# A change to a kernel

A Trainium2 kernel in raw Bass. Each change is traced through the code before it is run; then its result is given, and at the end why.

## The reference

~~~python
import math
import jax, jax.numpy as jnp
from jax import lax
import numpy as np
D_MODEL = 1024
BATCH = 1
SEQ = 256
DEPTH = 1
D_MIX = D_MODEL
ATT_HEADS = 8
HEAD_DIM = 64
D_ATT = ATT_HEADS * HEAD_DIM
CONV_GROUPS = 8
D_CONV = D_MIX - D_ATT
CONV_WIDTH = 31
Q_BLOCK = 128
N_EXPERTS = 32
TOP_K = 4
D_FF = 1024
SWIGLU_LIMIT = 7.0
SWIGLU_ALPHA = 1.702
RMS_EPS = 1e-6
LN_EPS = 1e-5
MASK_VALUE = -1e30
D_IN = 3 * D_ATT + ATT_HEADS + 2 * D_CONV
kernel_name = "hybrid_fox_conformer_moe_layer"
def rmsnorm(x, g):
    xf = x.astype(jnp.float32)
    y = xf * lax.rsqrt(jnp.mean(xf * xf, axis=-1, keepdims=True) + RMS_EPS)
    return (y * g.astype(jnp.float32)).astype(x.dtype)
def layernorm(x, g, b):
    xf = x.astype(jnp.float32)
    mu = jnp.mean(xf, axis=-1, keepdims=True)
    var = jnp.mean(jnp.square(xf - mu), axis=-1, keepdims=True)
    y = (xf - mu) * lax.rsqrt(var + LN_EPS)
    return (y * g.astype(jnp.float32) + b.astype(jnp.float32)).astype(x.dtype)
def forgetting_attention(q, k, v, log_f):
    B, H, T, Dh = q.shape
    scale = 1.0 / math.sqrt(Dh)
    c = lax.cumsum(log_f, axis=2)
    k_pos = jnp.arange(T)
    n_blocks = T // Q_BLOCK
    def one_block(i):
        start = i * Q_BLOCK
        q_blk = lax.dynamic_slice_in_dim(q, start, Q_BLOCK, axis=2)
        c_blk = lax.dynamic_slice_in_dim(c, start, Q_BLOCK, axis=2)
        s = jnp.einsum('bhqd,bhkd->bhqk', q_blk, k).astype(jnp.float32) * scale
        s = s + c_blk[..., :, None] - c[..., None, :]
        q_pos = start + jnp.arange(Q_BLOCK)
        causal = k_pos[None, :] <= q_pos[:, None]
        s = jnp.where(causal, s, MASK_VALUE)
        p = jax.nn.softmax(s, axis=-1).astype(v.dtype)
        return jnp.einsum('bhqk,bhkd->bhqd', p, v)
    o = lax.map(one_block, jnp.arange(n_blocks))
    o = jnp.transpose(o, (1, 0, 3, 2, 4))
    return o.reshape(B, T, H * Dh)
def conformer_conv(glu_in, w_dw, b_dw, ln_g, ln_b):
    a, g = jnp.split(glu_in, 2, axis=-1)
    u = a * jax.nn.sigmoid(g)
    y = lax.conv_general_dilated(
        u, w_dw[:, None, :], window_strides=(1,),
        padding=[(CONV_WIDTH - 1, 0)],
        dimension_numbers=('NWC', 'WIO', 'NWC'),
        feature_group_count=D_CONV) + b_dw
    y = layernorm(y, ln_g, ln_b)
    return jax.nn.silu(y)
def moe_ffn(x, w_router, b_router, w_gu, b_gu, w_down, b_down):
    logits = (x @ w_router + b_router).astype(jnp.float32)
    top_vals, top_idx = lax.top_k(logits, TOP_K)
    top_w = jax.nn.softmax(top_vals, axis=-1)
    gates = jnp.sum(jax.nn.one_hot(top_idx, N_EXPERTS, dtype=jnp.float32)
                    * top_w[..., None], axis=1).astype(x.dtype)
    def expert(acc, params):
        wgu_e, bgu_e, wd_e, bd_e, gate_e = params
        h = x @ wgu_e + bgu_e
        hg, hu = h[:, :D_FF], h[:, D_FF:]
        hg = jnp.minimum(hg, SWIGLU_LIMIT)
        hu = jnp.clip(hu, -SWIGLU_LIMIT, SWIGLU_LIMIT)
        act = (hu + 1.0) * (hg * jax.nn.sigmoid(SWIGLU_ALPHA * hg))
        y = act @ wd_e + bd_e
        return acc + gate_e[:, None] * y, None
    acc0 = jnp.zeros_like(x)
    out, _ = lax.scan(expert, acc0, (w_gu, b_gu, w_down, b_down, gates.T))
    return out
def setup_inputs(seed: int = 0) -> dict:
    key = jax.random.key(seed)
    ks = jax.random.split(key, 20)
    f32 = jnp.float32
    nrm = lambda k, shape, s: jax.random.normal(k, shape, f32) * s
    return {
        "x": nrm(ks[0], (BATCH, SEQ, D_MODEL), 1.0),
        "norm_mix_g": 1.0 + nrm(ks[1], (D_MODEL,), 0.02),
        "w_in": nrm(ks[2], (D_MODEL, D_IN), D_MODEL ** -0.5),
        "b_f": jax.random.uniform(ks[3], (ATT_HEADS,), f32, 1.0, 5.0),
        "b_glu": nrm(ks[4], (2 * D_CONV,), 0.02),
        "w_dw": nrm(ks[5], (CONV_WIDTH, D_CONV), CONV_WIDTH ** -0.5),
        "b_dw": nrm(ks[6], (D_CONV,), 0.02),
        "ln_g": 1.0 + nrm(ks[7], (D_CONV,), 0.02),
        "ln_b": nrm(ks[8], (D_CONV,), 0.02),
        "w_out": nrm(ks[9], (D_MIX, D_MODEL), D_MIX ** -0.5),
        "norm_ffn_g": 1.0 + nrm(ks[10], (D_MODEL,), 0.02),
        "w_router": nrm(ks[11], (D_MODEL, N_EXPERTS), D_MODEL ** -0.5),
        "b_router": nrm(ks[12], (N_EXPERTS,), 0.01),
        "w_gu": nrm(ks[13], (N_EXPERTS, D_MODEL, 2 * D_FF), D_MODEL ** -0.5),
        "b_gu": nrm(ks[14], (N_EXPERTS, 2 * D_FF), 0.02),
        "w_down": nrm(ks[15], (N_EXPERTS, D_FF, D_MODEL), D_FF ** -0.5),
        "b_down": nrm(ks[16], (N_EXPERTS, D_MODEL), 0.02),
        "norm_final_g": 1.0 + nrm(ks[17], (D_MODEL,), 0.02),
    }
def reference(x, norm_mix_g, w_in, b_f, b_glu, w_dw, b_dw, ln_g, ln_b, w_out,
              norm_ffn_g, w_router, b_router, w_gu, b_gu, w_down, b_down,
              norm_final_g):
    B, T, D = x.shape
    h = x
    for _ in range(DEPTH):
        xn = rmsnorm(h, norm_mix_g)
        proj = xn @ w_in
        o0 = 0
        q = proj[..., o0:o0 + D_ATT]; o0 += D_ATT
        k = proj[..., o0:o0 + D_ATT]; o0 += D_ATT
        v = proj[..., o0:o0 + D_ATT]; o0 += D_ATT
        f_logit = proj[..., o0:o0 + ATT_HEADS]; o0 += ATT_HEADS
        glu_in = proj[..., o0:o0 + 2 * D_CONV] + b_glu
        heads = lambda t: jnp.transpose(t.reshape(B, T, ATT_HEADS, HEAD_DIM), (0, 2, 1, 3))
        log_f = jax.nn.log_sigmoid((f_logit + b_f).astype(jnp.float32))
        log_f = jnp.transpose(log_f, (0, 2, 1))
        att_o = forgetting_attention(heads(q), heads(k), heads(v), log_f)
        conv_o = conformer_conv(glu_in, w_dw, b_dw, ln_g, ln_b)
        mixed = jnp.concatenate([att_o, conv_o], axis=-1)
        h = h + mixed @ w_out
        hn = rmsnorm(h, norm_ffn_g).reshape(B * T, D)
        h = h + moe_ffn(hn, w_router, b_router, w_gu, b_gu, w_down, b_down).reshape(B, T, D)
    return rmsnorm(h, norm_final_g)
_drawn_inputs = setup_inputs
def setup_inputs(seed=0):
    import zlib
    import numpy as np
    out = dict(_drawn_inputs(seed))
    spreads = {}
    factors = {'b_gu': 5.555, 'b_down': 6.379, 'norm_final_g': 2.869}
    for name, (base, spread) in spreads.items():
        noise = np.random.default_rng([zlib.crc32(name.encode()), seed]).standard_normal(out[name].shape)
        drawn = base * np.exp(spread * noise) if base else spread * noise
        out[name] = __import__('jax').numpy.asarray(drawn.astype(out[name].dtype))
    for name, factor in factors.items():
        out[name] = (out[name] * factor).astype(out[name].dtype)
    return out
~~~

## The kernel

This version passes the check below. Parts that the changes do not touch are left out, as marked.

~~~python
from contextlib import ExitStack
import concourse.bass as bass
import numpy as np
from concourse import mybir
F32 = mybir.dt.float32
BF16 = mybir.dt.bfloat16
I32 = mybir.dt.int32
U32 = mybir.dt.uint32
ALU = mybir.AluOpType
ACT = mybir.ActivationFunctionType
AX = mybir.AxisListType
P = 128
# ... lines 13 to 16 left out
RMS_EPS = 1e-6
# ... lines 18 to 21 left out
CAP = 64
def hybrid_layer(nc, x, norm_mix_g, w_in, b_f, b_glu, w_dw, b_dw, ln_g, ln_b, w_out, norm_ffn_g,
                 w_router, b_router, w_gu, b_gu, w_down, b_down, norm_final_g, out):
    _, SEQ, D = x.shape
    HEADS = b_f.shape[0]
    D_CONV = b_dw.shape[0]
    D_ATT = D - D_CONV
    DH = D_ATT // HEADS
    TAPS = w_dw.shape[0]
    E = w_router.shape[1]
    D_FF = w_down.shape[1]
    TB = SEQ // P
    KB = D // P
    CB = D_CONV // P
    FB = D_FF // P
    HALF = D // 2
# ... lines 38 to 50 left out
    LOOP_FROM = E % UNROLL
# ... lines 52 to 61 left out
    with ExitStack() as ctx:
        def sb(name, shape, dt):
            return ctx.enter_context(nc.sbuf_tensor(name, shape, dt))
        def sem(name):
            return ctx.enter_context(nc.semaphore(name))
# ... lines 67 to 70 left out
        region_m = sb("region_m", [P, 4224], F32)
        CONV_Y, T1_PARTS = 2176, 1536
        x_sb = region_q[:, :].rearrange("p (t d) -> p t d", t=TB)
        q_aug = region_q[:, :].rearrange("p (h t) -> p h t", h=HEADS)
        hn = region_q[:, :].rearrange("p (t d) -> p t d", t=TB)
        gate_h, sig_h, up_h = (region_q[:, 512 * n:512 * (n + 1)] for n in range(3))
        result = hn
        xn = region_k[:, :].rearrange("p (t d) -> p t d", t=TB)
        k_aug = region_k[:, :].rearrange("p (h t) -> p h t", h=HEADS)
        h_t = region_k[:, :].rearrange("p (k t) -> p k t", k=KB)
# ... lines 81 to 84 left out
        act_t_flat, y_sb, scatter_flat = (region_x[:, 512 * n:512 * (n + 1)] for n in (1, 2, 3))
        act_t = act_t_flat.rearrange("p (j n) -> p j n", j=4)
        scatter_sb = scatter_flat.rearrange("p (j n) -> p j n", j=4)
# ... lines 88 to 96 left out
        final_gain = region_m[:, CONV_Y + 1024:CONV_Y + 2048]
# ... lines 98 to 107 left out
        ident = sb("ident", [P, P], F32)
# ... lines 109 to 120 left out
        wr_sb = sb("wr_sb", [P, KB, E], F32)
        br_row = sb("br_row", [P, E], F32)
        stat = sb("stat", [P, 16], F32)
        spare = sb("spare", [P, 3 * SEQ], F32)
        ln_s = spare[:, SEQ:3 * SEQ].rearrange("p (n t) -> p n t", n=2)
        logits_t = spare[0:E, 0:SEQ]
# ... lines 127 to 130 left out
        logits = sb("logits", [P, TB, E], F32)
# ... lines 132 to 143 left out
        select = sb("select", [P, TB, CAP], BF16)
        weighted = sb("weighted", [P, TB, 3 * CAP], F32)
        resid = ctx.enter_context(nc.psum_tensor("resid", [P, TB, D], F32))
        work = ctx.enter_context(nc.psum_tensor("work", [P, 4, 512], F32))
        GATE_BANK, UP_BANK, TURN_BANK, OUT_BANK = range(4)
# ... lines 149 to 152 left out
        x_again_in, bdown_in, decay_in, result_out = sem("x_again_in"), sem("bdown_in"), sem("decay_in"), sem("result_out")
# ... lines 154 to 163 left out
        ln_step, normed, swish_sig, conv_ready = sem("ln_step"), sem("normed"), sem("swish_sig"), sem("conv_ready")
        scores_done, max_step, max_ready, exp_done, sum_step, probs_ready = sem("scores_done"), sem("max_step"), sem("max_ready"), sem("exp_done"), sem("sum_step"), sem("probs_ready")
        probs_turned, probs_t_ready, att_done, att_copied = sem("probs_turned"), sem("probs_t_ready"), sem("att_done"), sem("att_copied")
        conv_added, h_done, h_copied, h_squared, h_mean, h_root, h_scale = sem("conv_added"), sem("h_done"), sem("h_copied"), sem("h_squared"), sem("h_mean"), sem("h_root"), sem("h_scale")
        h1_copied, h_turned, ht_ready = sem("h1_copied"), sem("h_turned"), sem("ht_ready")
        part_act, part_dve, part_pool = sem("part_act"), sem("part_dve"), sem("part_pool")
        logits_done, logits_t_ready, logits_turned = sem("logits_done"), sem("logits_t_ready"), sem("logits_turned")
        top_step, top_diff, top_exp, gates_ready, chosen_ready = sem("top_step"), sem("top_diff"), sem("top_exp"), sem("gates_ready"), sem("chosen_ready")
        places_done, gates_turned, gates_t_ready, place_ready, over_ready = sem("places_done"), sem("gates_turned"), sem("gates_t_ready"), sem("place_ready"), sem("over_ready")
        select_ready, gathered, tok_t_ready = sem("select_ready"), sem("gathered"), sem("tok_t_ready")
        weighted_ready, weighted_turned, scatter_ready = sem("weighted_ready"), sem("weighted_turned"), sem("scatter_ready")
        gate_clamped, up_clamped, sig_ready, glu_ready, act_ready = sem("gate_clamped"), sem("up_clamped"), sem("sig_ready"), sem("glu_ready"), sem("act_ready")
        act_turned, act_t_ready, y_ready, scattered = sem("act_turned"), sem("act_t_ready"), sem("y_ready"), sem("scattered")
# ... lines 177 to 184 stand in the diff
            s = first_slot(name)
            view = ring[:, s * SLOT:(s + 2) * SLOT]
            return view.rearrange("p (k n) -> p k n", k=4 if name.startswith("out") else KB)
        def chunk(s):
# ... lines 189 to 191 left out
        def experts(eng, one, peel=0):
            first = LOOP_FROM + peel
            for e in range(first):
                one(e, e, 0)
            with eng.Fori(0, LOOPS - peel // UNROLL) as turn:
                for u in range(UNROLL):
                    one(turn * UNROLL + (first + u), first + u, turn)
        def extras(eng, one):
            eng.wait_ge(over_ready, 1)
            total = eng.value_load(over_all[0:1, 0:1], min_val=0, max_val=E)
            with eng.If(total > 0):
                with eng.Fori(0, E) as e:
                    more = eng.value_load(over[0:1, 0, bass.ds(e, 1)], min_val=0, max_val=1)
                    before = eng.value_load(over[0:1, 1, bass.ds(e, 1)], min_val=0, max_val=E)
                    with eng.If(more > 0):
                        with eng.Fori(0, SEQ // CAP - 1) as r:
                            one(e, r + 1, before * (SEQ // CAP - 1) + r)
            return total
        block = ctx.enter_context(nc.Block())
        @block.sync
        def _(sp):
            for t in range(TB):
                sp.dma_start(x_sb[:, t, :], x[0, t * P:(t + 1) * P, :]).then_inc(x_in[t], 16)
            at = 0
            for vec, n in ((norm_mix_g, KB), (b_glu, 2 * CB), (b_dw, CB), (ln_g, CB), (ln_b, CB), (norm_ffn_g, KB)):
                sp.dma_start(vec_rows[at:at + n, :], vec.rearrange("(a p) -> a p", p=P)).then_inc(vecs_in, 16)
                at += n
            sp.dma_start(dw_rows, w_dw).then_inc(dw_in, 16)
            for name in PIECES:
                s = first_slot(name)
                if name.startswith("out"):
                    first = D_ATT if name == "out_conv" else 0
                    src = w_out[first:first + HALF, :].rearrange("(k p) n -> p k n", p=P)
# ... lines 225 to 227 left out
                sp.dma_start(piece(name), src).then_inc(slot_full[s], 16)
                if name == "glu_g":
                    src = b_gu.rearrange("(e g) (u h n) -> g u e h n", g=2, u=2, h=2)
                    for part in range(3):
                        for g in range(2):
                            for u in range(2):
                                c = (2 * g + u) * HALF
                                sp.dma_start(bgu_raw[32 * part:32 * part + 32, c:c + HALF], src[g, u]).then_inc(bgu_in, 16)
            released = {"glu_a": (proj_done, 5), "glu_g": (proj_done, 5), "q": (proj_done, 7), "k": (proj_done, 9),
                        "v": (proj_done, 11), "out_conv": (conv_added, 1), "out_att": (h_done, 3)}
            last_use = {ROWS_SLOT: ((vecs_turned, 1),), DECAY_SLOT: ((decay_in, 32), (count_ready, 1)),
                        BGU_SLOT: ((bgu_cast, 4),), X_SLOT: ((x_added, 1),), SLOTS - 1: ((logits_done, TB),)}
            def load_chunk(e, i, s):
                if i < UP_CHUNKS:
                    sp.dma_start(chunk(s), w_gu[e, i * P:(i + 1) * P, :]).then_inc(slot_full[s], 16)
                else:
                    j = 2 * (i - UP_CHUNKS)
                    src = w_down[e, j * P:(j + 2) * P, :].rearrange("(b p) n -> p b n", p=P)
                    sp.dma_start(chunk(s).rearrange("p (b n) -> p b n", b=2), src).then_inc(slot_full[s], 16)
            def expert(e, k, turn):
                for i in range(CHUNKS):
                    number = CHUNKS * k + i
                    if number >= SLOTS:
                        sp.wait_ge(slots_used, turn * (UNROLL * CHUNKS) + number - SLOTS + 1)
                    elif number in last_use:
                        for used in last_use[number]:
                            sp.wait_ge(*used)
                    elif number >= FIRST_PIECE:
                        sp.wait_ge(*released[PIECES[(number - FIRST_PIECE) // 2]])
                    load_chunk(e, i, slot_of(k, i))
            experts(sp, expert, peel=UNROLL)
            def extra(e, r, o):
                sp.wait_ge(slots_used, o * CHUNKS + CHUNKS * E)
# ... lines 261 to 270 stand in the diff
            pool.wait_ge(ident_step, 1)
            nc.gpsimd.affine_select(out=ident[:, :], in_=ident[:, :], compare_op=ALU.not_equal, fill=1.0,
                                    base=0, pattern=[[-1, P]], channel_multiplier=1).then_inc(ident_ready, 1)
            nc.gpsimd.memset(u_pad[:, :, 0:PAD], 0.0).then_inc(pads_ready, 1)
# ... lines 275 to 288 left out
            nc.gpsimd.iota(count_i, pattern=[[1, SEQ]], base=1, channel_multiplier=0).then_inc(count_step, 1)
# ... lines 290 to 305 left out
            def glu(c):
                pool.wait_ge(proj_copied, c + 2)
                nc.gpsimd.tensor_tensor(u_pad[:, c, PAD:PAD + SEQ], u_pad[:, c, PAD:PAD + SEQ], conv_y[:, c, :], ALU.mult)\
# ... lines 309 to 329 left out
            def third_part(t):
                pool.wait_ge(part_act, 2 * t + 2)
                nc.gpsimd.tensor_tensor(hn_parts[t][:, 2, :], hn[:, t, :], hn_parts[t][:, 1, :], ALU.subtract).then_inc(part_pool, 1)
# ... lines 333 to 337 left out
        def _(act):
            act.dma_start(wf_sb[:, :, :], w_in[:, F_COL:F_COL + HEADS].rearrange("(k p) n -> p k n", p=P)).then_inc(wf_in, 16)
            act.dma_start(bf_col[:, :], b_f.rearrange("(a b) -> a b", b=1)).then_inc(bf_in, 16)
            def mean_square(src, junk, into, done):
                nc.scalar.activation(junk, src, ACT.Square, accum_out=into).then_inc(done, 1)
            act.wait_ge(ident_ready, 1)
            nc.scalar.activation(stat[:, 15:16], ident[:, 0:1], ACT.Sqrt)
            for t in range(TB):
# ... lines 346 to 348 left out
                nc.scalar.activation(stat[:, 4 + t:5 + t], stat[:, 2 + t:3 + t], ACT.Sqrt).then_inc(x_root, 1)
            act.wait_ge(vecs_turned, 1)
            nc.scalar.activation(cols[:, :], work[:, 3, 0:36], ACT.Copy).then_inc(cols_ready, 1)
            nc.scalar.activation(dw_cols[:, :, :], work[:, 3, 64:64 + 32 * CB].rearrange("p (c j) -> p c j", c=CB)[:, :, 0:TAPS],
                                 ACT.Copy).then_inc(cols_ready, 1)
            act.dma_start(wr_sb[:, :, :], w_router.rearrange("(k p) n -> p k n", p=P)).then_inc(router_in, 16)
            act.dma_start(br_row[:, :], b_router.partition_broadcast(P)).then_inc(router_in, 16)
            act.wait_ge(proj_done, 1)
            act.wait_ge(bf_in, 16)
            nc.scalar.activation(fg[:, 0, :], work[0:HEADS, 0, 0:SEQ], ACT.Identity, bias=bf_col[:, :]).then_inc(proj_copied, 1)
# ... lines 359 to 365 left out
            for c in range(CB):
# ... lines 367 to 374 left out
                nc.scalar.activation(conv_odd[:, c, :], u_pad[:, c, 1:1 + SEQ], ACT.Copy, scale=dw_cols[:, c, 1:2]).then_inc(taps_started, 1)
                if c == 1:
                    act.wait_ge(bgu_in, 16 * 12)
                    nc.scalar.activation(flat[0:96, :], bgu_raw[0:96, :], ACT.Copy).then_inc(bgu_cast, 1)
# ... lines 379 to 382 left out
            for rows, rests in ((slice(32, 64), 1), (slice(64, 96), 2)):
                act.wait_ge(bgu_rest, rests)
                nc.scalar.activation(flat[rows, :], bgu_raw[rows, :], ACT.Copy).then_inc(bgu_cast, 1)
            def split_heads(n):
                dst, first = (q_aug if n < 8 else k_aug), 4 * (n % 2)
# ... lines 388 to 396 left out
            nc.scalar.activation(flat[64:96, :], bgu_raw[64:96, :], ACT.Copy).then_inc(bgu_cast, 1)
# ... lines 398 to 401 left out
            def copy_values(n):
                act.wait_ge(proj_done, n)
                nc.scalar.activation(v_sb[:, n - 10, :], work[:, BANK_OF[n], :], ACT.Copy).then_inc(proj_copied, 1)
# ... lines 405 to 419 left out
            def copy_output(qb):
                act.wait_ge(att_done, 2 if qb == 0 else len(GROUPS))
                nc.scalar.activation(att_y[:, :, qb * P:(qb + 1) * P], work[:, O_BANK, :].rearrange("p (k t) -> p k t", k=4),
                                     ACT.Copy).then_inc(att_copied, 1)
            exps(0)
            act.wait_ge(var_ready, 1)
            nc.scalar.activation(ln_s[:, 1, :], ln_s[:, 0, :], ACT.Sqrt).then_inc(root_ready, 1)
# ... lines 427 to 431 left out
            done.then_inc(swish_sig, 1)
            copy_values(11)
            exps(2)
            exps(3)
# ... lines 436 to 456 stand in the diff
                    nc.scalar.activation(hn_parts[t][:, 0, :], resid[:, t, :], ACT.Copy, scale=stat[:, 14 + t:15 + t]).then_inc(part_act, 1)
                else:
                    act.wait_ge(part_dve, t + 1)
# ... lines 460 to 480 stand in the diff
            act.wait_ge(top_diff, 1)
            nc.scalar.activation(top_w[:, 1, :, :], top_w[:, 0, :, :], ACT.Exp).then_inc(top_exp, 1)
            act.wait_ge(gates_turned, 1)
            act.wait_ge(moe_zeroed, 2)
            nc.scalar.activation(gates_t[0:E, :], work[0:E, TURN_BANK, 0:SEQ], ACT.Copy).then_inc(gates_t_ready, 1)
            def expert_pass(n, is_first=False):
                act.wait_ge(gate_clamped, n + 1)
                nc.scalar.activation(sig_h, gate_h, ACT.Sigmoid, scale=SWIGLU_ALPHA).then_inc(sig_ready, 1)
                act.wait_ge(act_turned, n + 1)
# ... lines 490 to 496 stand in the diff
            experts(act, lambda e, k, turn: expert_pass(e, is_first=(k == 0)))
# ... lines 498 to 513 stand in the diff
            for t in range(TB):
                inv_rms(t, stat[:, t:t + 1], (stat[:, 2 + t:3 + t], stat[:, 4 + t:5 + t]), stat[:, 6 + t:7 + t],
                        x_squared, x_mean, x_root, x_scale)
                V.tensor_scalar(xn[:, t, :], x_sb[:, t, :], stat[:, 6 + t:7 + t], None, ALU.mult).then_inc(xn_ready, 1)
            dve.wait_ge(cols_ready, 1)
            for n in range(4):
                t, g = n // 2, n % 2
                dve.wait_ge(xn_turned, n + 1)
                V.tensor_tensor(xn_t[:, 4 * g:4 * g + 4, t * P:(t + 1) * P], work[:, n, :].rearrange("p (k t) -> p k t", k=4),
                                cols[:, G_MIX + 4 * g:G_MIX + 4 * g + 4].unsqueeze(2).to_broadcast([P, 4, P]),
                                ALU.mult).then_inc(xnt_ready, 1)
            dve.wait_ge(proj_copied, 1)
            V.scalar_tensor_tensor(fg[:, 1, :], fg[:, 0, :], -1.0, fg[:, 0, :], ALU.mult, ALU.min).then_inc(fg_step, 1)
            dve.wait_ge(decay_exp, 1)
            V.tensor_scalar(fg[:, 3, :], fg[:, 2, :], 1.0, None, ALU.add).then_inc(fg_step, 1)
# ... lines 529 to 532 left out
            V.tensor_tensor_scan(fg[:, 4, :], fg[:, 1, :], fg[:, 5, :], 0.0, ALU.mult, ALU.add).then_inc(fg_step, 1)
            dve.wait_ge(fg_step, 5)
            V.tensor_scalar(fg[:, 2, :], fg[:, 4, :], 1.0 / SCALE, None, ALU.mult).then_inc(decay_ready, 1)
            V.tensor_scalar(fg[:, 3, :], fg[:, 4, :], -1.0 / SCALE, None, ALU.mult).then_inc(decay_ready, 1)
            FIRST = 2
            OPS = TAPS - FIRST + 1
            with dve.Fori(0, CB) as c:
                dve.wait_ge(taps_started, FIRST * c + FIRST)
                for j in range(FIRST, TAPS):
# ... lines 542 to 544 left out
                    V.scalar_tensor_tensor(acc, u_pad[:, c, j:j + SEQ], dw_cols[:, c, j:j + 1], acc, ALU.mult, ALU.add)\
                        .then_inc(tap_done, 1)
                dve.wait_ge(tap_done, c * OPS + OPS - 1)
                V.tensor_tensor(conv_y[:, c, :], conv_y[:, c, :], conv_odd[:, c, :], ALU.add).then_inc(tap_done, 1)
            dve.wait_ge(mean_done, 1)
            V.tensor_tensor(conv_y, conv_y, work[:, MEAN_BANK, 0:SEQ].unsqueeze(1).to_broadcast([P, CB, SEQ]), ALU.subtract)\
# ... lines 551 to 560 left out
            def normalise(g):
# ... lines 562 to 565 left out
                V.reciprocal(asum[:, g, 0:n], asum[:, g, 0:n]).then_inc(sum_step, 1)
# ... lines 567 to 578 left out
            V.tensor_scalar(ln_s[:, 0, :], work[:, VAR_BANK, 0:SEQ], LN_EPS, None, ALU.add).then_inc(var_ready, 1)
            normalise(0)
            dve.wait_ge(root_ready, 1)
            V.reciprocal(ln_s[:, 0, :], ln_s[:, 1, :]).then_inc(ln_step, 1)
            dve.wait_ge(ln_step, 1)
            V.tensor_tensor(conv_y, conv_y, ln_s[:, 0, :].unsqueeze(1).to_broadcast([P, CB, SEQ]), ALU.mult)\
# ... lines 585 to 589 left out
            for c in range(CB):
                V.tensor_scalar(conv_y[:, c, :], conv_y[:, c, :], cols[:, LN_G + c:LN_G + c + 1],
                                cols[:, LN_B + c:LN_B + c + 1], ALU.mult, ALU.add).then_inc(ln_step, 1)
            dve.wait_ge(ln_step, 1 + CB)
            V.tensor_tensor(conv_y, conv_y, ln_tmp, ALU.mult).then_inc(conv_ready, 1)
# ... lines 595 to 603 left out
            def then(ins):
                steps[0] += 1
                ins.then_inc(top_step, 1)
                dve.wait_ge(top_step, steps[0])
            dve.wait_ge(count_ready, 3)
            then(V.tensor_scalar(expert_no[:, :], count[:, 0:E], -1.0, None, ALU.add))
            dve.wait_ge(router_in, 32)
            def copy_h_turned(t, g):
                dve.wait_ge(h_turned, 2 * t + g + 1)
# ... lines 613 to 628 stand in the diff
                then(V.tensor_copy(top_i[:, t, :], top8_i[:, t, 0:TOP_K]))
                then(V.tensor_tensor(onehot[:, 0, t, :, :], expert_no[:, :].unsqueeze(1).to_broadcast([P, TOP_K, E]),
                                     top_i[:, t, :].unsqueeze(2).to_broadcast([P, TOP_K, E]), ALU.is_equal))
                then(V.tensor_reduce(chosen[:, t, :], onehot[:, 0, t, :, :].rearrange("p k e -> p e k"), AX.X, ALU.add))
                V.tensor_copy(chosen_b[:, t, :], chosen[:, t, :]).then_inc(chosen_ready, 1)
            dve.wait_ge(h_done, 1)
# ... lines 635 to 647 stand in the diff
                            ALU.mult).then_inc(place_ready, 1)
            dve.wait_ge(place_ready, 1)
            def select_tokens(e, r, g):
                dve.wait_ge(gathered, g)
                for t in range(TB):
                    done = V.tensor_scalar(select[:, t, :], count[:, bass.ds(r * CAP, CAP)], place[:, t, bass.ds(e, 1)], None,
                                           ALU.is_equal)
                done.then_inc(select_ready, 1)
            def weigh_tokens(e, r, n, is_first=False):
                if not is_first:
                    dve.wait_ge(weighted_turned, n)
                for t in range(TB):
                    done = V.tensor_scalar(weighted[:, t, CAP:2 * CAP], count[:, bass.ds(r * CAP, CAP)],
                                           place[:, t, bass.ds(e, 1)], gates[:, t, bass.ds(e, 1)], ALU.is_equal, ALU.mult)
                done.then_inc(weighted_ready, 1)
            def expert_pass(n):
                dve.wait_ge(slots_used, n * CHUNKS + UP_CHUNKS)
                V.tensor_scalar(gate_h, work[:, GATE_BANK, :], SWIGLU_LIMIT, None, ALU.min).then_inc(gate_clamped, 1)
                V.tensor_scalar(up_h, work[:, UP_BANK, :], SWIGLU_LIMIT, -SWIGLU_LIMIT, ALU.min, ALU.max).then_inc(up_clamped, 1)
                dve.wait_ge(gate_clamped, n + 1)
                dve.wait_ge(sig_ready, n + 1)
                V.tensor_tensor(sig_h, sig_h, gate_h, ALU.mult).then_inc(glu_ready, 1)
                dve.wait_ge(glu_ready, n + 1)
                dve.wait_ge(up_clamped, n + 1)
                V.scalar_tensor_tensor(up_h, up_h, 1.0, sig_h, ALU.add, ALU.mult).then_inc(act_ready, 1)
            def copy_tokens(g):
                dve.wait_ge(gathered, g + 1)
                V.tensor_tensor(tok_t, work[:, OUT_BANK, :].rearrange("p (k c) -> p k c", k=KB),
                                cols[:, G_FFN:G_FFN + KB].unsqueeze(2).to_broadcast([P, KB, CAP]), ALU.mult).then_inc(tok_t_ready, 1)
# ... lines 677 to 681 left out
            then(V.reduce_sum(top_s[:, 0, :], top_w[:, 1, :, :], AX.X))
            then(V.reciprocal(top_s[:, 1, :], top_s[:, 0, :]))
            then(V.tensor_tensor(top_w[:, 2, :, :], top_w[:, 1, :, :], top_s[:, 1, :].unsqueeze(2).to_broadcast([P, TB, TOP_K]),
                                 ALU.mult))
            for t in range(TB):
                then(V.tensor_tensor(onehot[:, 1, t, :, :], onehot[:, 0, t, :, :],
                                     top_w[:, 2, t, :].unsqueeze(2).to_broadcast([P, TOP_K, E]), ALU.mult))
            V.tensor_reduce(gates[:, :, :], onehot[:, 1, :, :, :].rearrange("p t k e -> p t e k"), AX.X, ALU.add)\
                .then_inc(gates_ready, 1)
            dve.wait_ge(gates_ready, 1)
            then(V.tensor_scalar(over_f[:, 0, :], work[0:1, TURN_BANK, TB * E:TB * E + E], float(CAP), None, ALU.is_gt))
            then(V.memset(over_f[:, 3, :], 1.0))
            then(V.tensor_tensor_scan(over_f[:, 1, :], over_f[:, 3, :], over_f[:, 0, :], 0.0, ALU.mult, ALU.add))
            then(V.tensor_tensor(over_f[:, 2, :], over_f[:, 1, :], over_f[:, 0, :], ALU.subtract))
            then(V.tensor_copy(over[:, 0, :], over_f[:, 0, :]))
            then(V.tensor_copy(over[:, 1, :], over_f[:, 2, :]))
            V.tensor_copy(over_all[:, :], over_f[:, 1, E - 1:E]).then_inc(over_ready, 1)
            def expert(e, k, turn):
                weigh_tokens(e, 0, e, is_first=(k == 0))
# ... lines 701 to 705 left out
                select_tokens(e, r, o + (E + 1))
                copy_tokens(o + (E + 1))
                weigh_tokens(e, r, o + E)
                expert_pass(o + E)
# ... lines 710 to 719 stand in the diff
                return nc.tensor.matmul(out_, lhsT, rhs, start=start, stop=stop, skip_group_check=True)
            def keep_warm(n, out_):
                for _ in range(n):
                    mm(out_, ident[:, :], ident[:, :], True, True)
            pe.wait_ge(ident_ready, 1)
            keep_warm(10, resid[:, 0, 0:P])
            def turn_normed(n):
                t, g = n // 2, n % 2
                pe.wait_ge(xn_ready, t + 1)
                for j in range(4):
                    last = nc.tensor.transpose(work[:, n, j * P:(j + 1) * P], xn[:, t, (4 * g + j) * P:(4 * g + j + 1) * P], ident[:, :])
# ... lines 731 to 734 left out
            nc.tensor.transpose(work[:, 3, 0:36], vec_rows, ident[0:36, 0:36])
            pe.wait_ge(dw_in, 16)
            for c in range(CB):
                last = nc.tensor.transpose(work[:, 3, 64 + 32 * c:64 + 32 * c + TAPS], dw_rows[:, c * P:(c + 1) * P],
                                           ident[0:TAPS, 0:TAPS])
# ... lines 740 to 745 left out
            def columns(bank, at, name, c):
                for kb in range(KB):
                    last = mm(work[:, bank, at:at + SEQ], piece(name)[:, kb, c * P:(c + 1) * P], xn_t[:, kb, :], kb == 0, kb == KB - 1)
                return last
            keep_warm(4, resid[:, 0, 0:P])
            pe.wait_ge(xnt_ready, 4)
            pe.wait_ge(wf_in, 16)
            for kb in range(KB):
                last = mm(work[0:HEADS, 0, 0:SEQ], wf_sb[:, kb, :], xn_t[:, kb, :], kb == 0, kb == KB - 1)
# ... lines 755 to 759 left out
            for c in range(CB):
# ... lines 761 to 764 left out
                columns(BANK_OF[2 + c], SEQ, "glu_g", c).then_inc(proj_done, 1)
# ... lines 766 to 822 left out
            def project(name, t, h):
                for kb in range(4):
                    last = mm(resid[:, t, h * HALF:(h + 1) * HALF],
                              (conv_y if name == "out_conv" else att_y)[:, kb, t * P:(t + 1) * P],
                              piece(name)[:, kb, h * HALF:(h + 1) * HALF], False, False)
                return last
# ... lines 829 to 844 left out
            fill = [("out_conv", 0, 0), ("out_conv", 0, 1), ("out_att", 0, 0), ("out_att", 0, 1),
                    ("out_conv", 1, 0), ("out_conv", 1, 1)]
            pe.wait_ge(conv_ready, 1)
            arrived("out_conv")
            arrived("out_att")
            def fill_in(count_):
                for _ in range(count_):
                    name, t, h = fill.pop(0)
                    if (name, t, h) == ("out_att", 0, 0):
                        pe.wait_ge(att_copied, 1)
                    last = project(name, t, h)
                    if (name, t, h) == ("out_att", 0, 1):
                        last.then_inc(h_done, 1)
# ... lines 858 to 874 left out
            def turn_h(t, g):
                if t == 0:
                    pe.wait_ge(h_copied, 1)
                    pe.wait_ge(exp_done, len(GROUPS))
                else:
                    pe.wait_ge(h1_copied, g + 1)
                    if g > 0:
                        pe.wait_ge(ht_ready, 1)
                for j in range(4):
                    last = nc.tensor.transpose(work[:, HT_BANKS[t][g], j * P:(j + 1) * P], hn[:, t, (4 * g + j) * P:(4 * g + j + 1) * P],
                                               ident[:, :])
# ... lines 886 to 919 stand in the diff
                    mm(work[:, TURN_BANK, t * E:(t + 1) * E], (upto if s == t else ones_b)[:, :], chosen_b[:, s, :], s == 0, s == t)
            for s in range(TB):
                last = mm(work[0:1, TURN_BANK, TB * E:TB * E + E], ones_b[:, 0:1], chosen_b[:, s, :], s == 0, s == TB - 1)
            last.then_inc(places_done, 1)
            def gather(g):
                pe.wait_ge(select_ready, g + 1)
                for kb in range(KB):
                    for n in range(3 * TB):
                        last = mm(work[:, OUT_BANK, kb * CAP:(kb + 1) * CAP], hn_parts[n // 3][:, n % 3, kb * P:(kb + 1) * P],
                                  select[:, n // 3, :], n == 0, n == 3 * TB - 1)
                last.then_inc(gathered, 1)
            def turn_gates():
                pe.wait_ge(gates_ready, 1)
                pe.wait_ge(over_ready, 1)
                for t in range(TB):
                    last = nc.tensor.transpose(work[0:E, TURN_BANK, t * P:(t + 1) * P], gates[:, t, :], ident[:, :])
                last.then_inc(gates_turned, 1)
            def add_bdown():
                pe.wait_ge(bdown_in, 16)
                pe.wait_ge(gates_t_ready, 1)
                for t in range(TB):
                    for h in range(2):
                        mm(resid[:, t, h * HALF:(h + 1) * HALF], gates_t[:, t * P:(t + 1) * P], bdown_sb[:, h * HALF:(h + 1) * HALF], False, False)
            def scatter(n, t):
                if t == 0:
# ... lines 945 to 952 stand in the diff
                for bank in (GATE_BANK, UP_BANK):
                    mm(work[:, bank, :], bias_sel[:, e // 2, :], bgu_parts[:, e % 2, bank * 512:(bank + 1) * 512], True, False)
                pe.wait_ge(tok_t_ready, g + 1)
                for kb in range(KB):
                    if is_first and kb == KB // 2:
                        turn_gates()
                    arrived_chunk(kb)
                    w = chunk(slot(kb))
                    for bank in (GATE_BANK, UP_BANK):
                        for h in range(2):
# ... lines 963 to 970 stand in the diff
                        else:
                            pe.wait_ge(scatter_ready, n)
                        pe.wait_ge(weighted_ready, n + 1)
                        for h in range(2):
                            for t in range(TB):
                                last = nc.tensor.transpose(work[:, TURN_BANK, (h * TB + t) * P:(h * TB + t + 1) * P],
                                                           weighted[:, t, (1 - h) * CAP:(1 - h) * CAP + P], ident[:, :])
                        last.then_inc(weighted_turned, 1)
                if next_g is not None:
                    if not is_first:
                        pe.wait_ge(y_ready, n)
# ... lines 982 to 987 stand in the diff
                last.then_inc(act_turned, 1)
                pe.wait_ge(act_t_ready, n + 1)
                if next_g is not None:
                    pe.wait_ge(tok_t_ready, next_g + 1)
                for m in range(DOWN_CHUNKS):
                    arrived_chunk(UP_CHUNKS + m)
                    w = chunk(slot(UP_CHUNKS + m))
                    for b in range(2):
                        f = 2 * m + b
                        lhsT = act_t[:, f % 4, (f // 4) * CAP:(f // 4 + 1) * CAP]
                        for h in range(2):
# ... lines 999 to 1005 stand in the diff
            pe.wait_ge(bgu_cast, 4)
            experts(pe, lambda e, k, turn: expert_pass(e, e, e, e + 1, lambda i: slot_arrived(k, i, turn), lambda i: slot_of(k, i),
                                                       is_first=(k == 0)))
            for t in range(TB):
                scatter(E - 1, t)
            def extra(e, r, o):
# ... lines 1012 to 1014 left out
                for t in range(TB):
                    scatter(o + E, t)
# ... lines 1017 to 1019 left out
def kernel(**inputs):
# ... lines 1021 to 1028 left out
    result = nc.dram_tensor("result", inputs["x"].shape, F32, kind="ExternalOutput").ap()
    hybrid_layer(nc, *args, result)
    return run_bass_kernel_spmd(nc, [arrays], core_ids=[0]).results[0]["result"]
~~~

## The check

Each version is built for the chip and then run in the instruction-level simulator with its race detector on. The run must end, and the outputs must be finite and agree with the reference within bounds. A version can fail by a data race, a semaphore race, a deadlock, NaN or inf, wrong values, a read of memory that it has not written, or a refusal by the build. The simulator fills memory that was never written with NaN and refuses most reads of bytes that still belong to an earlier tile.

## Change 1, to the kernel above

~~~diff
--- before.py
+++ after.py
@@ -177,8 +177,9 @@
         o_squared, o_mean, o_root, o_scale, result_ready = sem("o_squared"), sem("o_mean"), sem("o_root"), sem("o_scale"), sem("result_ready")
         BANK_OF = {n: (n - 1) % 4 for n in range(1, 10)} | {10: 1, 11: 3}
         MEAN_BANK = VAR_BANK = 0
+        HALVES = 2 * TB
         HT_BANKS = ((1, 2), (0, 1))
-        LOGITS_BANK, CHOICE_BANK = 3, 2
+        LOGITS_BANKS, CHOICE_BANKS = (3, 2), (0, 1)
         def first_slot(name):
             return FIRST_PIECE + 2 * PIECES.index(name)
         def piece(name):
@@ -261,10 +262,11 @@
                 for i in range(CHUNKS):
                     load_chunk(e, i, slot_of(E, i))
             extras(sp, extra)
-            for t in range(TB):
-                sp.wait_ge(result_ready, t + 1)
-                sp.dma_start(out[0, t * P:(t + 1) * P, :], result[:, t, :]).then_inc(result_out, 16)
-            sp.wait_ge(result_out, 16 * TB)
+            for n in range(HALVES):
+                t, half = n // 2, slice(n % 2 * HALF, (n % 2 + 1) * HALF)
+                sp.wait_ge(result_ready, n + 1)
+                sp.dma_start(out[0, t * P:(t + 1) * P, half], result[:, t, half]).then_inc(result_out, 16)
+            sp.wait_ge(result_out, 16 * HALVES)
         @block.gpsimd
         def _(pool):
             nc.gpsimd.memset(ident[:, :], 0.0).then_inc(ident_step, 1)
@@ -436,21 +438,17 @@
             copy_output(0)
             for g in range(4, len(GROUPS)):
                 exps(g)
-            def square_h(t):
-                if t == 0:
-                    act.wait_ge(h_copied, 1)
-                    act.wait_ge(conv_ready, 1)
-                else:
-                    act.wait_ge(h1_copied, 2)
-                mean_square(hn[:, t, :], region_m[:, 1024:2048] if t == 0 else region_m[:, T1_PARTS:T1_PARTS + 1024],
-                            stat[:, 8 + t:9 + t], h_squared)
             def root_h(t):
-                act.wait_ge(h_mean, t + 1)
+                act.wait_ge(h_mean, 1 if t == 0 else 3)
                 nc.scalar.activation(stat[:, 12 + t:13 + t], stat[:, 10 + t:11 + t], ACT.Sqrt).then_inc(h_root, 1)
             def copy_h1(half):
                 act.wait_ge(h_done, 2 + half)
                 nc.scalar.activation(hn[:, 1, half * HALF:(half + 1) * HALF], resid[:, 1, half * HALF:(half + 1) * HALF],
                                      ACT.Copy).then_inc(h1_copied, 1)
+                act.wait_ge(h1_copied, half + 1)
+                at = T1_PARTS + half * HALF
+                mean_square(hn[:, 1, half * HALF:(half + 1) * HALF], region_m[:, at:at + HALF], (stat[:, 9:10], stat[:, 0:1])[half],
+                            h_squared)
             def cast_part(t, n):
                 if n == 0:
                     act.wait_ge(h_scale, t + 1)
@@ -460,21 +458,22 @@
                     nc.scalar.activation(hn_parts[t][:, 1, :], hn[:, t, :], ACT.Copy).then_inc(part_act, 1)
             def copy_logits(t):
                 act.wait_ge(logits_done, t + 1)
-                nc.scalar.activation(logits_t[:, t * P:(t + 1) * P], work[0:E, 3, t * P:(t + 1) * P], ACT.Copy)\
+                nc.scalar.activation(logits_t[:, t * P:(t + 1) * P], work[0:E, LOGITS_BANKS[t], 0:P], ACT.Copy)\
                     .then_inc(logits_t_ready, 1)
-            square_h(0)
+            act.wait_ge(h_copied, 1)
+            act.wait_ge(conv_ready, 1)
+            mean_square(hn[:, 0, :], region_m[:, 1024:2048], stat[:, 8:9], h_squared)
             copy_output(1)
             act.wait_ge(moe_zeroed, 1)
             act.dma_start(bdown_sb[0:E, :], b_down).then_inc(bdown_in, 16)
             root_h(0)
             cast_part(0, 0)
+            cast_part(0, 1)
             copy_h1(0)
-            copy_logits(0)
-            cast_part(0, 1)
             copy_h1(1)
-            square_h(1)
             root_h(1)
             cast_part(1, 0)
+            copy_logits(0)
             copy_logits(1)
             cast_part(1, 1)
             act.dma_start(final_gain, norm_final_g.partition_broadcast(P)).then_inc(final_gain_in, 16)
@@ -490,7 +489,7 @@
                 nc.scalar.activation(act_t_flat, work[:, GATE_BANK, :], ACT.Copy).then_inc(act_t_ready, 1)
                 act.wait_ge(weighted_turned, n + 1)
                 if not is_first:
-                    act.wait_ge(scattered, n * TB)
+                    act.wait_ge(scattered, n * HALVES)
                 nc.scalar.activation(scatter_flat, work[:, TURN_BANK, :], ACT.Copy).then_inc(scatter_ready, 1)
                 act.wait_ge(slots_used, n * CHUNKS + CHUNKS)
                 nc.scalar.activation(y_sb, work[:, OUT_BANK, :], ACT.Copy).then_inc(y_ready, 1)
@@ -498,16 +497,28 @@
             total = extras(act, lambda e, r, o: expert_pass(o + E))
             nc.scalar.activation(stat[:, 15:16], stat[:, 14:15], ACT.Sqrt).then_inc(o_root, 1)
             for t in range(TB):
-                act.wait_ge(scattered, total * (TB * (SEQ // CAP - 1)) + (TB * (E - 1) + t + 1))
-                mean_square(resid[:, t, :], work[:, GATE_BANK:UP_BANK + 1, :].rearrange("p b n -> p (b n)"), stat[:, t:t + 1], o_squared)
-                act.wait_ge(o_mean, t + 1)
-                nc.scalar.activation(stat[:, 4 + t:5 + t], stat[:, 2 + t:3 + t], ACT.Sqrt).then_inc(o_root, 1)
+                for h in range(2):
+                    act.wait_ge(scattered, total * (HALVES * (SEQ // CAP - 1)) + (HALVES * (E - 1) + 2 * t + h + 1))
+                    mean_square(resid[:, t, h * HALF:(h + 1) * HALF], work[:, GATE_BANK + h, :],
+                                stat[:, 2 * t + h:2 * t + h + 1], o_squared)
+                act.wait_ge(o_mean, 2 * t + 2)
+                nc.scalar.activation(stat[:, 8 + t:9 + t], stat[:, 4 + t:5 + t], ACT.Sqrt).then_inc(o_root, 1)
         @block.vector
         def _(dve):
             V = nc.vector
             def inv_rms(n, src, mid, into, squared_sem, mean_sem, root_sem, scale_sem, roots_before=0):
                 dve.wait_ge(squared_sem, n + 1)
                 V.tensor_scalar(mid[0], src, 1.0 / D, RMS_EPS, ALU.mult, ALU.add).then_inc(mean_sem, 1)
+                dve.wait_ge(root_sem, n + 1 + roots_before)
+                V.reciprocal(into, mid[1]).then_inc(scale_sem, 1)
+                dve.wait_ge(scale_sem, n + 1)
+            def inv_rms_of_halves(n, squared_before, first, second, partial, mid, into, squared_sem, mean_sem, root_sem, scale_sem,
+                                  roots_before=0):
+                dve.wait_ge(squared_sem, squared_before + 1)
+                V.tensor_scalar(partial, first, 1.0 / D, RMS_EPS, ALU.mult, ALU.add).then_inc(mean_sem, 1)
+                dve.wait_ge(mean_sem, squared_before + 1)
+                dve.wait_ge(squared_sem, squared_before + 2)
+                V.tensor_scalar(mid[0], second, 1.0 / D, partial, ALU.mult, ALU.add).then_inc(mean_sem, 1)
                 dve.wait_ge(root_sem, n + 1 + roots_before)
                 V.reciprocal(into, mid[1]).then_inc(scale_sem, 1)
                 dve.wait_ge(scale_sem, n + 1)
@@ -613,16 +624,13 @@
                 V.tensor_tensor(h_t[:, 4 * g:4 * g + 4, t * P:(t + 1) * P], work[:, HT_BANKS[t][g], :].rearrange("p (k t) -> p k t", k=4),
                                 cols[:, G_FFN + 4 * g:G_FFN + 4 * g + 4].unsqueeze(2).to_broadcast([P, 4, P]),
                                 ALU.mult).then_inc(ht_ready, 1)
-            def scale_h(t):
-                inv_rms(t, stat[:, 8 + t:9 + t], (stat[:, 10 + t:11 + t], stat[:, 12 + t:13 + t]), stat[:, 14 + t:15 + t],
-                        h_squared, h_mean, h_root, h_scale)
             def less_first_part(t):
                 dve.wait_ge(part_act, 2 * t + 1)
                 V.scalar_tensor_tensor(hn[:, t, :], resid[:, t, :], stat[:, 14 + t:15 + t], hn_parts[t][:, 0, :],
                                        ALU.mult, ALU.subtract).then_inc(part_dve, 1)
             def choose(t):
                 dve.wait_ge(logits_turned, t + 1)
-                then(V.scalar_tensor_tensor(logits[:, t, :], work[:, CHOICE_BANK, t * E:(t + 1) * E], stat[:, 14 + t:15 + t], br_row[:, :],
+                then(V.scalar_tensor_tensor(logits[:, t, :], work[:, CHOICE_BANKS[t], 0:E], stat[:, 14 + t:15 + t], br_row[:, :],
                                             ALU.mult, ALU.add))
                 then(V.max(out=top8[:, t, :], in_=logits[:, t, :]))
                 then(V.max_index(out=top8_i[:, t, :], in_max=top8[:, t, :], in_values=logits[:, t, :]))
@@ -635,13 +643,14 @@
             V.tensor_copy(hn[:, 0, :], resid[:, 0, :]).then_inc(h_copied, 1)
             copy_h_turned(0, 0)
             copy_h_turned(0, 1)
-            scale_h(0)
+            inv_rms(0, stat[:, 8:9], (stat[:, 10:11], stat[:, 12:13]), stat[:, 14:15], h_squared, h_mean, h_root, h_scale)
             less_first_part(0)
             copy_h_turned(1, 0)
+            inv_rms_of_halves(1, 1, stat[:, 9:10], stat[:, 0:1], stat[:, 1:2], (stat[:, 11:12], stat[:, 13:14]), stat[:, 15:16],
+                              h_squared, h_mean, h_root, h_scale)
+            copy_h_turned(1, 1)
+            less_first_part(1)
             choose(0)
-            copy_h_turned(1, 1)
-            scale_h(1)
-            less_first_part(1)
             choose(1)
             dve.wait_ge(places_done, 1)
             V.tensor_tensor(place[:, :, 0:E], work[:, TURN_BANK, 0:TB * E].rearrange("p (t e) -> p t e", t=TB), chosen[:, :, :],
@@ -710,10 +719,13 @@
             extras(dve, extra)
             dve.wait_ge(final_gain_in, 16)
             for t in range(TB):
-                inv_rms(t, stat[:, t:t + 1], (stat[:, 2 + t:3 + t], stat[:, 4 + t:5 + t]), stat[:, 6 + t:7 + t],
-                        o_squared, o_mean, o_root, o_scale, roots_before=1)
-                V.scalar_tensor_tensor(result[:, t, :], resid[:, t, :], stat[:, 6 + t:7 + t], final_gain,
-                                       ALU.mult, ALU.mult).then_inc(result_ready, 1)
+                inv_rms_of_halves(t, 2 * t, stat[:, 2 * t:2 * t + 1], stat[:, 2 * t + 1:2 * t + 2], stat[:, 4 + t:5 + t],
+                                  (stat[:, 6 + t:7 + t], stat[:, 8 + t:9 + t]), stat[:, 10 + t:11 + t],
+                                  o_squared, o_mean, o_root, o_scale, roots_before=1)
+                for h in range(2):
+                    half = slice(h * HALF, (h + 1) * HALF)
+                    V.scalar_tensor_tensor(result[:, t, half], resid[:, t, half], stat[:, 10 + t:11 + t], final_gain[:, half],
+                                           ALU.mult, ALU.mult).then_inc(result_ready, 1)
         @block.tensor
         def _(pe):
             def mm(out_, lhsT, rhs, start, stop):
@@ -886,34 +898,33 @@
                 last.then_inc(h_turned, 1)
             def route(t, blocks):
                 for kb in blocks:
-                    last = mm(work[0:E, LOGITS_BANK, t * P:(t + 1) * P], wr_sb[:, kb, :], h_t[:, kb, t * P:(t + 1) * P],
+                    last = mm(work[0:E, LOGITS_BANKS[t], 0:P], wr_sb[:, kb, :], h_t[:, kb, t * P:(t + 1) * P],
                               kb == 0, kb == KB - 1)
                 return last
             def turn_logits(t):
                 pe.wait_ge(logits_t_ready, t + 1)
-                if t > 0:
-                    pe.wait_ge(chosen_ready, t)
-                nc.tensor.transpose(work[:, CHOICE_BANK, t * E:(t + 1) * E], logits_t[:, t * P:(t + 1) * P], ident[0:E, 0:E])\
+                nc.tensor.transpose(work[:, CHOICE_BANKS[t], 0:E], logits_t[:, t * P:(t + 1) * P], ident[0:E, 0:E])\
                     .then_inc(logits_turned, 1)
             turn_h(0, 0)
             turn_h(0, 1)
             fill_in(1)
             pe.wait_ge(att_copied, 2)
             project("out_att", 1, 0).then_inc(h_done, 1)
+            project("out_att", 1, 1).then_inc(h_done, 1)
+            turn_h(1, 0)
             pe.wait_ge(router_in, 32)
             pe.wait_ge(ht_ready, 2)
             pe.wait_ge(probs_t_ready, len(GROUPS))
-            route(0, range(KB)).then_inc(logits_done, 1)
-            turn_h(1, 0)
-            turn_logits(0)
-            project("out_att", 1, 1).then_inc(h_done, 1)
+            route(0, range(0, KB // 2))
+            turn_h(1, 1)
+            route(0, range(KB // 2, KB)).then_inc(logits_done, 1)
             pe.wait_ge(ht_ready, 3)
             route(1, range(0, KB // 2))
-            turn_h(1, 1)
+            turn_logits(0)
             pe.wait_ge(ht_ready, 4)
             route(1, range(KB // 2, KB)).then_inc(logits_done, 1)
             turn_logits(1)
-            keep_warm(12, work[:, GATE_BANK, 0:P])
+            keep_warm(12, work[:, LOGITS_BANKS[0], 0:P])
             pe.wait_ge(chosen_ready, TB)
             for t in range(TB):
                 for s in range(t + 1):
@@ -945,8 +956,7 @@
                     pe.wait_ge(scatter_ready, n + 1)
                     pe.wait_ge(y_ready, n + 1)
                 for h in range(2):
-                    last = mm(resid[:, t, h * HALF:(h + 1) * HALF], scatter_sb[:, h * TB + t, :], y_sb, False, False)
-                last.then_inc(scattered, 1)
+                    mm(resid[:, t, h * HALF:(h + 1) * HALF], scatter_sb[:, h * TB + t, :], y_sb, False, False).then_inc(scattered, 1)
             def slot_arrived(k, i, turn):
                 pe.wait_ge(slot_full[slot_of(k, i)], turn * (16 * ROUNDS) + 16 * uses_of(k, i))
             def expert_pass(e, n, g, next_g, arrived_chunk, slot, is_first=False):
@@ -963,8 +973,8 @@
                             c = bank * D_FF + h * HALF
                             last = mm(work[CAP * h:CAP * (h + 1), bank, :], tok_t[:, kb, :], w[:, c:c + HALF], False, kb == KB - 1)
                     last.then_inc(slots_used, 1)
-                    if kb < TB and next_g is not None and not is_first:
-                        scatter(n - 1, kb)
+                    if kb == 0 and next_g is not None and not is_first:
+                        scatter(n - 1, 0)
                     if kb == KB - 2:
                         if is_first:
                             pe.wait_ge(gates_t_ready, 1)
@@ -982,6 +992,8 @@
                     gather(next_g)
                 if is_first:
                     add_bdown()
+                elif next_g is not None:
+                    scatter(n - 1, 1)
                 pe.wait_ge(act_ready, n + 1)
                 for j in range(4):
                     last = nc.tensor.transpose(work[:, GATE_BANK, j * P:(j + 1) * P], up_h[:, j * P:(j + 1) * P], ident[:, :])
@@ -999,7 +1011,7 @@
                             last = mm(work[CAP * h:CAP * (h + 1), OUT_BANK, :], lhsT, w[:, b * D + h * HALF:b * D + (h + 1) * HALF],
                                       f == 0, f == FB - 1)
                     last.then_inc(slots_used, 1)
-            keep_warm(6, work[:, GATE_BANK, 0:P])
+            keep_warm(6, work[:, LOGITS_BANKS[0], 0:P])
             pe.wait_ge(part_pool, TB)
             gather(0)
             pe.wait_ge(bias_sel_ready, 3)
~~~

### Trace

1. Hunks in order.
- Constants: `HALVES = 2 * TB` = 4, `LOGITS_BANKS = (3, 2)`, `CHOICE_BANKS = (0, 1)`.
- SP: the output is stored in four [128, 512] pieces, with waits `result_ready` 1..4 and `result_out` 64.
- ACT: `square_h` is gone. `copy_h1(half)` also squares its half, junk in region_m at 1536 or 2048, sums in stat 9 and stat 0. `root_h(1)` waits `h_mean` 3, `copy_logits` reads bank 3 then 2, and the call order changes.
- ACT expert pass: waits `scattered` n*4.
- ACT tail: squares per half into stat 2t+h with junk in bank h, waits `o_mean` 2t+2, then takes a root.
- DVE: adds `inv_rms_of_halves`; `choose` reads banks 0/1; order changes; final scaling goes by halves.
- PE: `route`, `turn_h` and `turn_logits` are reordered, the `chosen_ready` wait is removed, and warm-up matmuls move to bank 3.
- PE scatter: one increment per half; `scatter(n-1, 1)` moves after the gather.

2. Does the new ACT/DVE/PE order deadlock?
- PE: `turn_h(0,*)`, fill, `out_att` (1,0) and (1,1) giving `h_done` 2 and 3, then `turn_h(1,0)` waiting `h1_copied` 1.
- ACT reaches `copy_h1(0)` after `cast_part(0,1)`, which waits `part_dve` 1. DVE gives that in `less_first_part(0)` after `part_act` 1 and `h_scale` 1; these need only `h_turned` 2 and `h_squared` 1.
- DVE then needs `h_turned` 3 (PE, reachable), `h_squared` 3 (ACT `copy_h1(1)`, reachable), and `h_turned` 4 (PE after half of route 0, with `ht_ready` 2).
- `less_first_part(1)` needs `part_act` 3, given by `cast_part(1,0)` ahead of `copy_logits(0)`. `logits_done` 1 and 2 need `ht_ready` 2, 3 and 4 only. There is no cycle.

3. Counts for the h norm. `h_squared` goes 1, 2, 3. `h_mean` gets 1 from token block 0, 2 from the partial, 3 from the final sum. The helper waits `squared_before + 1` = 2 on both semaphores, then `squared_before + 2` = 3 on the squares. `root_h(1)` waits 3, reads stat 11 and writes stat 13; the call passes `(stat[:, 11:12], stat[:, 13:14])`. These agree. Immediate 1/D beside a [P,1] pointer `partial` is a legal scalar pair, since the Trainium skill page on VectorE allows either kind of scalar operand. Stat 0 and 1 were last read by DVE in the x norm, whose waits precede all of this.

4. Junk bytes in region_m.
- Half 0 writes 1536..2048, inside the 1024..2048 that ACT already used as junk for token block 0; that earlier write is complete by `h_squared` 1, then `h_mean` 1, which `root_h(0)` waits on.
- Half 1 writes 2048..2560, which meets CONV_Y at 2176. Are the `out_conv` reads over? It waits `h_done` 3, and the increment is on `out_att` (1,1), issued after the last `out_conv`. The TensorE page states that matmuls complete in program order, so they are.
- `cast_part(1,0)` comes after `h_mean` 3 and `h_scale` 2, which follow `h_squared` 3. The exact `hn_parts` views are left out; T1_PARTS names the second one's start.

5. hn hazards: `less_first_part(1)` overwrites hn[:, 1]. PE's reads end by `h_turned` 4, waited in `copy_h_turned(1, 1)`, and ACT's square reads end by `h_squared` 3. Both precede it.

6. Work banks.
- `turn_h(1,0)` writes bank 0 and no longer follows the `probs_t_ready` wait. Could bank 0 still be read? `h1_copied` 1 follows every `exps` and `copy_output(1)` on ACT; that needs `att_done` for all groups, hence every probability copy. The intermediate attention lines are left out, but printed waits cover the ACT side and the finished products.
- `turn_h(1,1)` on bank 1 waits `ht_ready` 1. `route(1)` on bank 2 follows `ht_ready` 3, past the read of (0,1).
- `turn_logits(0)` on bank 0 follows `ht_ready` 3, the DVE read of (1,0). `turn_logits(1)` on bank 1 follows `ht_ready` 4.
- With `chosen_ready` removed, DVE may read bank 0 while PE writes bank 1: different banks.
- Warm-up into bank 3 follows `logits_t_ready` 2, so ACT has finished bank 3. Expert banks 0 and 1 come after `chosen_ready` 2.
- Interleaved accumulation: route 0 (bank 3) is split by a transpose in bank 1, and route 1 (bank 2) by one in bank 0. `first_mm` clears only its own bank's bits, as the PSUM page states, so both partial sums survive.

7. Scatter counts. Pass 0: none. Pass n: `scatter(n-1, 0)` at kb 0, `scatter(n-1, 1)` after the gather and before the act transposes, so `scattered` is 4n before `act_turned` n+1. ACT's wait for 4n follows `act_turned`, so pass 1 meets 4, pass 16 meets 64, and pass 31 meets 124. The last two calls add 4, reaching 128. Scatter_sb and y_sb are rewritten only after 4n. An extra pass runs without a next gather, so neither inner scatter runs and its own pair adds 4: total 12 per overfull expert. The tail wait is `total * 12 + 124 + 2t + h + 1`, giving 125..128 at total 0; correct.

8. Tail PSUM: ACT reads resid bank 2t+h after that bank's own scatter; junk goes to work bank 0 or 1, whose users finished before `act_turned` and the following scatters. DVE reads resid block 0 while ACT may read block 1: disjoint banks. Output stores wait 1..4 in the order produced, with halves matching.

9. Tail statistics, t=0. ACT writes sums to stat 0 and 1. DVE calls `inv_rms_of_halves(t, 2 * t, ...)` with `stat[:, 4 + t:5 + t]` as `partial` and `(stat[:, 6 + t:7 + t], stat[:, 8 + t:9 + t])` as `mid`. So stat 4 = sum0/1024 + eps, and stat 6 = sum1/1024 + stat 4, the full mean. What does ACT root? The line is `nc.scalar.activation(stat[:, 8 + t:9 + t], stat[:, 4 + t:5 + t], ACT.Sqrt)`: it reads stat 4, the partial, not stat 6. For t=1 it reads stat 5 where the full mean is in stat 7. Nothing printed reads stat 6 or 7 after they are written here.

10. Is this ordered and finite? ACT waits `o_mean` 2 then 4, both beyond the partial writes (1 and 3), and stat 4 is not overwritten later. `o_root` becomes 2 and 3, as `roots_before=1` expects. DVE then takes the reciprocal of stat 8. The root is of half the sum of squares over the full D, so with halves of similar energy the output is about 1.41 times too large on every row. No race or NaN arises, since the partial is positive through eps.

11. Weighing: orders, counts and banks close on printed lines. The certain fault is the tail root reading `partial` instead of `mid[0]`, met on every schedule with finite values and an error near 40 percent. The forecast is that the run ends cleanly and the comparison with the reference fails.

Verdict before the run: it gives wrong values (chance of passing: 3 in 100).

### Result

The version gave wrong values.

~~~text
output 0 (1, 256, 1024): relative error 4.149e-01 (under 2e-2 is asked for); farthest at (0, 207, 459): 17.655574798583984 for 11.669571876525879
~~~

## Trying a fix

Step 9 found this fault: the tail root reads stat 4 + t, the partial, while `mid[0]` is stat 6 + t. Half of the squares gives roughly 1.41 times the output, as in the relative error 4.149e-01; at (0, 207, 459), in token block 1, 17.656 stands for 11.670, a ratio of 1.51 within an unequal split.

~~~diff
--- before.py
+++ after.py
@@ -503,5 +503,5 @@
                                 stat[:, 2 * t + h:2 * t + h + 1], o_squared)
                 act.wait_ge(o_mean, 2 * t + 2)
-                nc.scalar.activation(stat[:, 8 + t:9 + t], stat[:, 4 + t:5 + t], ACT.Sqrt).then_inc(o_root, 1)
+                nc.scalar.activation(stat[:, 8 + t:9 + t], stat[:, 6 + t:7 + t], ACT.Sqrt).then_inc(o_root, 1)
         @block.vector
         def _(dve):
~~~

The root now reads stat 6 and 7, which DVE writes with `o_mean` 2 and 4, exactly the counts that ACT waits for. Destinations 8 and 9, the reciprocals in 10 and 11 and all semaphore counts stay as they were. The middle norm already passes its full mean in stat 11 to its root. The remaining risk is a second numerical fault hidden beneath the large scale error, which seems small. Chance of passing: 95 in 100.

The patched version passed the check.

The run confirms that the root of the full mean restores the values; the patched version was not run on a chip. The patch cures the fault with one operand column. It adds no wait, gives up no overlap and keeps the whole change. The token block 1 norm, the other user of `inv_rms_of_halves`, already roots the column that its second `tensor_scalar` writes, so no other place needs mending.

## Why change 1 failed

The rule comes from the code: ACT's root must read the column that the second `tensor_scalar` writes, which is `mid[0]`. Before the change one `tensor_scalar` wrote `stat[:, 2 + t:3 + t]` and the root read that same column, so no partial existed to be taken for the mean. A chip would be harmed too: every access here is ordered, and the arithmetic itself is wrong.

The trace in hindsight. The forecast before the first run was right. Step 9 decided it by matching the `mid` columns against the operand of ACT's root, and step 10 gave the size of the error.

Step 2 is false where it says "`logits_done` 1 and 2 need `ht_ready` 2, 3 and 4 only". PE also waits `router_in` 32, `probs_t_ready` for all groups and, inside `turn_h(1, 1)`, `h1_copied` 2 before `logits_done` 1. It waits `logits_t_ready` 1 before `logits_done` 2. No cycle follows, since ACT issues `copy_h1(1)` before `copy_logits(0)`.

Step 2 is also false where it says that `part_act` 1 and `h_scale` 1 "need only `h_turned` 2 and `h_squared` 1". On ACT, `root_h(0)` and `cast_part(0, 0)` come after `copy_output(1)`, which waits `att_done` for all groups, and after the wait for `moe_zeroed` 1.

Step 8 is false where it has the users of work bank 0 finish before `act_turned`: ACT's copy into `act_t_flat` reads that bank after `act_turned`. It does finish before the last scatters, since PE waits `act_t_ready` ahead of them, so the junk writes are still safe.

Steps 4 and 6 rested partly on left-out lines: the `hn_parts` views and the attention code. The first run ended with a comparison, so no deadlock arose, and the patched version passed with those lines and the new order unchanged.

To carry over. When a one-step statistic is split into partial and final sums with renumbered scratch columns, match each column read on the other engine to the write that its semaphore value announces, since the count can be right while the column is the wrong one.
